# A change to a kernel

A Trainium2 kernel in Tile. Each change is traced through the code before it is run; then its result is given, and at the end why.

## The inputs

From the reference program:

~~~python
D_MODEL = 1024
BATCH = 1
SEQ = 1024
DEPTH = 1
DEC_BATCH = 8
DEC_SEQ = 8
PAST_LEN = 4096
PAGE_SIZE = 128
SSM_CH = 16
SSM_WIDTH = D_MODEL
SSM_GROUPS = SSM_WIDTH // SSM_CH
SSM_STATE = 64
HEAD_DIM = 64
HEADS_PER_GROUP = D_MODEL // 128
WINDOWS = (128, 512, 2048)
DILATIONS = (1, 4, 16)
N_ATTN_GROUPS = len(WINDOWS)
ATTN_WIDTH = N_ATTN_GROUPS * HEADS_PER_GROUP * HEAD_DIM
ATTN_OUT = HEADS_PER_GROUP * HEAD_DIM
PROJ_WIDTH = SSM_WIDTH + 3 * ATTN_WIDTH + 2 * D_MODEL
PEER_HEADS = 8
PEER_TOPK = 16
N_KEYS = 128
N_EXPERTS = N_KEYS * N_KEYS
PEER_HALF = 128
TOKEN_BLOCK = 128
EPS = 1e-6
kernel_name = "hybrid_s5_dilated_peer_decode_step"
~~~

The reference program's inputs, by name, type and shape:

~~~text
x_prompt: float32 [1, 1024, 1024]
x_sample: float32 [8, 8, 1024]
state_ssm_re: float32 [1, 8, 64, 64]
state_ssm_im: float32 [1, 8, 64, 64]
cache_kv_w128: float32 [1, 8, 128, 2, 8, 64]
cache_kv_w512: float32 [1, 8, 512, 2, 8, 64]
cache_kv_w2048: float32 [1, 8, 2048, 2, 8, 64]
g_mix: float32 [1, 1024]
w_in: float32 [1, 1024, 7680]
lam_re: float32 [1, 64, 64]
lam_im: float32 [1, 64, 64]
log_dt: float32 [1, 64]
b_re: float32 [1, 64, 64, 16]
b_im: float32 [1, 64, 64, 16]
c_re: float32 [1, 64, 16, 64]
c_im: float32 [1, 64, 16, 64]
d_skip: float32 [1, 64, 16]
w_glu_a: float32 [1, 1024, 1024]
w_glu_b: float32 [1, 1024, 1024]
w_attn_proj: float32 [1, 512, 1024]
w_out: float32 [1, 1024, 1024]
g_ffn: float32 [1, 1024]
w_qp: float32 [1, 1024, 2048]
sub_keys: float32 [1, 8, 2, 128, 128]
u_tab: float32 [1, 16384, 1024]
v_tab: float32 [1, 16384, 1024]
g_final: float32 [1024]
~~~

## The kernel

This version passes the check below. Parts that the changes do not touch are left out, as marked.

~~~python
from contextlib import ExitStack
import concourse.bass as bass
import concourse.tile as tile
from concourse import mybir
F32 = mybir.dt.float32
F32R = mybir.dt.float32r
I32 = mybir.dt.int32
U32 = mybir.dt.uint32
AF = mybir.ActivationFunctionType
ALU = mybir.AluOpType
AX = mybir.AxisListType
PSUM = bass.MemoryType.PSUM
DRAM = bass.MemoryType.DRAM
D = 1024
NEG = -1.0e30
LO = -3.0e38
DIL = (1, 4, 16)
EPS = 1e-6
NP, NT = (576, 512), (512, 576)
SPLITS = {512: ((0, 512),), 576: ((0, 288), (288, 576))}
TILES = {512: (0, 128, 256, 384), 576: (0, 128, 256, 384, 448)}
RATE = 1.9
WB = 3
# ... lines 24 to 35 stand in the diff
LOOK_AT = tuple(sum(LOOK_N[:i]) for i in range(4))
class Prog:
    def __init__(self, tc, a, stop=None):
        self.tc, self.nc, self.a, self.stop = tc, tc.nc, a, stop
        self.marks = []
        self.sides, self.inside, self.last = {}, False, None
    def mark(self, name):
        n = [i.name for i in self.nc.cur_bb.bb.instructions[-1:]]
        self.marks.append((name, int(n[0].split("-")[1]) + 1 if n else 0))
    def mm(self, out, lhsT, rhs, **kw):
        self.last = self.nc.tensor.matmul(out, lhsT=lhsT, rhs=rhs, **kw)
    def beside(self, name, gen, rate):
        self.sides[name] = [gen, rate, 0.0]
    def pace(self, name, rate):
        if name in self.sides:
            self.sides[name][1] = rate
    def tick(self, us):
        if self.inside:
            return
        for name in list(self.sides):
            s = self.sides[name]
            s[2] += us * s[1]
            while s[2] > 0 and name in self.sides:
                c = self.step(name)
                if name == "ahead":
                    us += c
    def step(self, name):
        s = self.sides[name]
        self.inside = True
        at = self.marks[-1][0]
        self.mark(name)
        c = next(s[0], None)
        self.mark(at)
        self.inside = False
        if c is None:
            del self.sides[name]
        else:
            s[2] -= c
        return c or 0.0
    def drain(self, name):
        while name in self.sides:
            c = self.step(name)
            if name == "ahead" and "gather" in self.sides:
                s = self.sides["gather"]
                s[2] += c * s[1]
                while s[2] > 0:
                    self.step("gather")
    def run_all(self, gen):
        for c in gen:
            self.tick(c)
    def after(self, inst):
        self.tc.add_manual_dep(inst.ins, self.last.ins.name, mybir.DependencyInfo(mybir.DependencyClass.NoSync, mybir.DependencyReason.DATA),
                               reason="pace")
        return inst
    def load_piece(self, src, n=1024, view=None):
        nc, wp = self.nc, self.wp
        raw = wp.tile([128, n], F32, name="wraw", tag="wraw", bufs=3)
# ... lines 93 to 99 left out
        return self.ps.tile([128, 512], F32, name="mm", tag="mm", bufs=5)
    def trt(self):
        return self.ps.tile([128, 512], F32, name="tr", tag="tr", bufs=2)
    def gemm_t(self, srcs, x, tiles, evac):
        nc = self.nc
        xh, xl = x
        p2 = [self.load_piece(s) for s in srcs]
        for ti, c0 in enumerate(tiles):
            ps = self.mmt()
            n = 0
            for dp in range(2):
                h, l = p2[dp]
                for d in range(4):
                    k = dp * 4 + d
                    w = slice(d * 256, d * 256 + 256)
                    for st, mv in ((xh, h), (xh, l), (xl, h)):
                        self.mm(ps[:, :256], st[:, k, c0:c0 + 128], mv[:, w], start=n == 0, stop=n == 23)
                        n += 1
            evac(ti, ps)
            yield 2.6
    def gemm_f(self, src, x, splits, nd=8, get=None):
        nc = self.nc
        xh, xl = x
        h, l = self.load_piece(src, nd * 128)
        out = []
        for c0, c1 in splits:
            ps = get() if get else self.mmt()
            n = 0
            for d in range(nd):
                w = slice(d * 128, d * 128 + 128)
                for st, mv in ((h, xh), (h, xl), (l, xh)):
                    self.mm(ps[:, :c1 - c0], st[:, w], mv[:, d, c0:c1], start=n == 0, stop=n == nd * 3 - 1)
                    n += 1
            out.append(ps)
        self.tick(0.64 * nd)
        return out
    def split(self, dh, dl, src, scale=1.0):
        nc = self.nc
        if scale == 1.0:
            nc.scalar.copy(dh, src)
            nc.vector.tensor_sub(dl, src, dh.bitcast(F32))
# ... lines 141 to 150 stand in the diff
        nc.vector.scalar_tensor_tensor(xn, xt, ss[:, 2:3], g[:rows], op0=ALU.mult, op1=ALU.mult)
        return xn
    def rsqrt(self, ss):
        v = self.nc.vector
        x, y, t = ss[:, 1:2], ss[:, 2:3], ss[:, 3:4]
        v.tensor_scalar(x, ss[:, 0:1], 1.0 / D, EPS, op0=ALU.mult, op1=ALU.add)
        v.tensor_scalar(t.bitcast(I32), x.bitcast(I32), 1, None, op0=ALU.logical_shift_right)
        v.tensor_copy(y, t.bitcast(I32))
# ... lines 159 to 165 stand in the diff
    def to_t(self, xn, rows, x, c0):
        nc = self.nc
        for b in range(2):
            ps = self.trt()
            v = ps.rearrange("p (d t) -> p d t", d=4)
            for d in range(4):
                k = (b * 4 + d) * 128
                nc.tensor.transpose(v[:, d, :rows], xn[:rows, k:k + 128], self.ident[:rows, :rows])
            self.split(x[0][:, b * 4:b * 4 + 4, c0:c0 + rows], x[1][:, b * 4:b * 4 + 4, c0:c0 + rows], v[:, :, :rows])
    def constants(self, cp):
        nc = self.nc
        self.ident = cp.tile([128, 128], F32, name="ident")
        nc.vector.memset(self.ident, 1.0)
        nc.gpsimd.affine_select(self.ident, self.ident, pattern=[[-1, 128]], compare_op=ALU.is_equal, fill=0.0,
                                base=0, channel_multiplier=1)
        self.mask = []
        for ty in range(2):
            m = cp.tile([128, 256], F32, name=f"mask{ty}")
            nc.vector.memset(m, 0.0)
            pv, cu = m[:, :128], m[:, 128:]
            nc.gpsimd.affine_select(cu, cu, pattern=[[-1, 128]], compare_op=ALU.is_ge, fill=NEG, base=0,
                                    channel_multiplier=1)
            if ty == 0:
                nc.gpsimd.affine_select(pv, pv, pattern=[[1, 128]], compare_op=ALU.is_ge, fill=NEG, base=0,
                                        channel_multiplier=-1)
            else:
                for x in (pv, cu):
                    nc.gpsimd.affine_select(x, x, pattern=[[-32, 4], [0, 32]], compare_op=ALU.is_ge, fill=NEG,
                                            base=0, channel_multiplier=1)
                    nc.gpsimd.affine_select(x, x, pattern=[[32, 4], [0, 32]], compare_op=ALU.is_ge, fill=NEG,
                                            base=31, channel_multiplier=-1)
            self.mask.append(m)
        self.io113 = cp.tile([128, sum(LOOK_N)], F32, name="io113")
        for o, m in zip(LOOK_AT, LOOK_MAX):
            at = 0
            for p in range(m):
                nb = m // (p + 1)
                nc.gpsimd.iota(self.io113[:, o:o + nb], pattern=[[1, nb]], base=at, channel_multiplier=0,
                               allow_small_or_imprecise_dtypes=True)
                at += 16 // (p + 1)
# ... lines 206 to 215 stand in the diff
            cp = es.enter_context(tc.tile_pool(name="consts", bufs=1))
            dp = self.dp = es.enter_context(tc.tile_pool(name="dram", bufs=1, space=DRAM))
            self.ps = es.enter_context(tc.tile_pool(name="ps", bufs=1, space=PSUM))
            self.wp = es.enter_context(tc.tile_pool(name="wp", bufs=1))
            self.cp = cp
            self.constants(cp)
            d = lambda n, s: dp.tile(s, F32, name=n)
            self.scr = []
            for h in range(2):
                self.scr.append(dict(
                    u=d(f"u_scr{h}", [NP[h], D]), q=d(f"q_scr{h}", [3, 128, 4, 512]), k=d(f"k_scr{h}", [3, 512, 512]),
# ... lines 227 to 240 left out
    def phases(self, es):
        tc, nc = self.tc, self.nc
        with tc.tile_pool(name="xp0", bufs=1) as xp, tc.tile_pool(name="pj0", bufs=1) as pj:
            x = self.xtiles(0, xp)
            self.run_all(self.inputs(0, x, pj))
            self.mark("proju0")
            self.run_all(self.project_u(0, x, pj))
            self.mark("setup")
            self.ssm_setup()
            self.sample_masks()
            self.mark("ssm0")
            self.ssm(0)
            self.mark("proj0")
# ... lines 254 to 260 stand in the diff
        self.peer_keys(0)
        self.pace("ahead", FILL[4])
# ... lines 263 to 270 stand in the diff
        self.mark("keys1")
# ... lines 272 to 279 stand in the diff
        yield from self.project(1, x, pj)
    def exp(self, pool, x, n):
        nc = self.nc
        v = nc.vector
        t = lambda nm, dt=F32: pool.tile([128, n], dt, name=nm, tag="exp" + nm, bufs=2)
        k, r, p = t("k"), t("r"), t("p")
        magic = 12582912.0
        v.tensor_scalar(k, x, 1.4426950408889634, magic, op0=ALU.mult, op1=ALU.add)
# ... lines 288 to 302 left out
    def ssm_setup(self):
        tc, nc, a = self.tc, self.nc, self.a
        v = nc.vector
        with tc.tile_pool(name="ssmset", bufs=1) as sp:
# ... lines 307 to 393 left out
            for hf in range(2):
                gs = slice(hf * 32, hf * 32 + 32)
                V = sp.tile([128, 32, 8, 16], F32, name="V", tag="V", bufs=1)
# ... lines 397 to 412 left out
                for j in range(8):
# ... lines 414 to 417 left out
                    st = sp.tile([128, 4, 128], F32, name="pst", tag="pst", bufs=2)
# ... lines 419 to 421 left out
                for j in range(8):
                    g0 = hf * 32 + 4 * j
                    ps = self.trt()
                    pv = ps.rearrange("p (g x) -> p g x", g=4)[:16]
# ... lines 426 to 428 left out
                    st = sp.tile([16, 4, 128], F32, name="kst", tag="kst", bufs=2)
# ... lines 430 to 434 left out
    def xtiles(self, h, xp):
        return xp.tile([128, 8, NP[h]], F32R, name="xnH"), xp.tile([128, 8, NP[h]], F32R, name="xnL")
    def inputs(self, h, x, xl):
# ... lines 438 to 440 left out
        g = xl.tile([128, D], F32, name="gmix")
        nc.sync.dma_start(g, a["g_mix"].to_broadcast([128, D]))
        for i in range(len(TILES[NP[h]])):
            rows = 128 if i < 4 else 64
            xt = xl.tile([128, D], F32, name="xt", tag="xt", bufs=nb)[:rows]
            nc.sync.dma_start(xt, a["xp"][h * 512 + i * 128:h * 512 + (i + 1) * 128] if i < 4 else a["xs"])
            xn = self.rms(xl, xt, g, bufs=nb)
            self.to_t(xn, rows, x, i * 128)
            yield 1.0
# ... lines 450 to 478 stand in the diff
            o = pj.tile([128, 256], F32, name="po", tag="po", bufs=4)
            rows = slice(0, 128) if ti < 4 else slice(64, 128)
            nc.scalar.copy(o[rows], ps[rows, :256])
            d = dst[ti * 128:(ti + 1) * 128, cols] if ti < 4 else dst_s[:, cols]
            nc.sync.dma_start(d, o[rows])
        return evac
    def project_u(self, h, x, pj):
# ... lines 486 to 490 left out
    def project(self, h, x, pj):
# ... lines 492 to 522 left out
        for g, n in enumerate((128, 512, 1024)):
# ... lines 524 to 528 left out
            if h == 0:
                nc.sync.dma_start(a[f"kvs{g}"][:, 0, :], self.ks[g])
                nc.sync.dma_start(a[f"kvs{g}"][:, 1, :], self.vs[g])
    def ssm(self, h):
        tc, nc, a, s = self.tc, self.nc, self.a, self.scr[h]
        sm = h == 0
        nk = 64 + 8 * sm
        ng = 8 if h else 16
        v = nc.vector
        with tc.tile_pool(name=f"ssm{h}", bufs=1) as sp:
# ... lines 539 to 545 stand in the diff
            else:
                v.tensor_copy(X[:, o], self.hfin)
            urow = s["u"].rearrange("(k t) c -> k t c", t=8)
            for q in range(64 // ng):
                uk = big("uk")[:nk].rearrange("k (s c) -> k s c", s=8)
                nc.sync.dma_start(uk, urow[:, :, q * 16 * ng:(q + 1) * 16 * ng])
                ug = big("ug")[:nk].rearrange("k (g s c) -> k g s c", g=ng, s=8)
                nc.scalar.copy(ug, uk[:, ::-1, :].rearrange("k s (g c) -> k g s c", g=ng))
                P = big("P").rearrange("p (g n) -> p g n", g=ng)
                nc.sync.dma_start(P, self.Pd[:, q * ng:q * ng + ng])
                for j0 in range(0, ng, 4):
# ... lines 557 to 562 left out
                    ps = self.trt()
                    pv = ps[:, :4 * nk].rearrange("p (g k) -> p g k", g=4)
                    for j in range(4):
                        self.mm(pv[:, j, :], P[:, j0 + j, :], U[:, g0 + j, :], start=True, stop=True)
                    nc.scalar.copy(X[:, o + 1:o + 65, g0:g0 + 4].rearrange("p k g -> p g k"), pv[:, :, nk - 64:])
                    if sm:
                        nc.scalar.copy(X[:, 73:81, g0:g0 + 4].rearrange("p k g -> p g k"), pv[:, :, 0:8])
                self.tick(SSMT[0])
            a8 = sp.tile([128, 8, 2, 64], F32, name="a8")
# ... lines 572 to 589 stand in the diff
            for i in range(1, 8):
                step(xv[:, i], xv[:, i - 1], one, [128, 8, 64])
                self.tick(SSMT[1])
# ... lines 593 to 601 stand in the diff
            else:
                v.tensor_copy(self.hfin, X[:, 72])
                step(X[:, 73:81], X[:, 0:8], one, [128, 8, 64])
                nc.sync.dma_start(a["ssm_s"], X[:, 73:81])
            hrow = [self.scr[i]["hs"].rearrange("(k t) c -> k t c", t=8) for i in range(2)]
            for q in range(64 // ng):
                M = big("M").rearrange("p (g x) -> p g x", g=ng)
                nc.sync.dma_start(M, self.Mx[:, q * ng:q * ng + ng, :])
                Q = big("Q").rearrange("p (g x) -> p g x", g=ng)
                nc.sync.dma_start(Q, self.Qd[:, q * ng:q * ng + ng, :])
                Y = big("Y")[:nk].rearrange("k (t c) -> k t c", t=8)
                for j0 in range(0, ng, 4):
                    ps = self.trt()
                    pv = ps[:nk].rearrange("k (g x) -> k g x", g=4)
                    for j in range(4):
                        gl = j0 + j
# ... lines 618 to 622 left out
                cols = slice(q * 16 * ng, (q + 1) * 16 * ng)
                if sm:
                    nc.sync.dma_start(hrow[1][0:8, :, cols], Y[0:8])
                    nc.sync.dma_start(hrow[0][:, :, cols], Y[8:72])
                else:
                    nc.sync.dma_start(hrow[1][8:72, :, cols], Y)
                self.tick(SSMT[2])
    def nat(self, x, g, i):
        if g == 0:
            return x[..., i * 128:(i + 1) * 128]
        if g == 1:
            return x[..., i:512:4]
        return None
# ... lines 636 to 706 stand in the diff
        hps = slice(2 * hf, 2 * hf + 2)
        cols = slice(256 * hf, 256 * hf + 256)
        kT = ap.tile([128, 2, (4 + 4 * h) * 128], F32, name="kT", tag="kT", bufs=2)
        V = ap.tile([128, 4 + 4 * h, 256], F32, name="V", tag="V", bufs=2)
        q = ap.tile([128, 2, 512], F32, name="q", tag="q", bufs=2)
        ctx.update(kT=kT, V=V, q=q)
        nc.sync.dma_start(q, s["q"][g, :, hps])
        def load(dst, src, j0, step):
            sl = dst[:, j0:j0 + 3 * step + 1:step, :]
# ... lines 716 to 719 left out
            else:
                sv = src.rearrange("(l i r) f -> r l i f", i=4, r=4)
# ... lines 722 to 724 left out
        if h:
            sa = self.scr[0]
# ... lines 727 to 734 left out
        for i in range(4):
# ... lines 736 to 744 left out
            ps = self.trt()
            for hp in range(2):
                nc.tensor.transpose(ps[:, hp * 128:(hp + 1) * 128], kn[:, hp * 128:(hp + 1) * 128], self.ident)
            nc.scalar.copy(kT[:, :, own[i] * 128:(own[i] + 1) * 128], ps[:, :256].rearrange("p (a k) -> p a k", a=2))
            if h == 0:
                nc.sync.dma_start(self.kT[g, :, hps, i * 128:(i + 1) * 128], kT[:, :, own[i] * 128:(own[i] + 1) * 128])
    def attn_scores(self, h, ap, ctx, i, stat):
        nc = self.nc
        v = nc.vector
        g, hf, kT, q = ctx["g"], ctx["hf"], ctx["kT"], ctx["q"]
# ... lines 755 to 761 stand in the diff
            for h2 in range(2):
                rows = slice(h2 * 64, h2 * 64 + 64)
                pv = pss[h2][:, hp * 256:hp * 256 + nk]
                self.mm(pv, q[rows, hp, i * 128:(i + 1) * 128], kT[rows, hp, k0:k0 + nk], start=True, stop=True)
        for h2 in range(2):
            for hp in range(2):
                pv = pss[h2][:, hp * 256:hp * 256 + nk]
                hd = 2 * hp + h2
                v.tensor_tensor_reduce(sm[:, hd, 256 - nk:], pv, mask[:, 256 - nk:], 1.0, LO,
                                       ALU.add, ALU.max, stat[:, i, 0, 4 * hf + hd:4 * hf + hd + 1])
        v.tensor_scalar(stat[:, i, 2, 4 * hf:4 * hf + 4], stat[:, i, 0, 4 * hf:4 * hf + 4], -0.125, None, op0=ALU.mult)
        for hd in range(4):
            c = slice(4 * hf + hd, 4 * hf + hd + 1)
            nc.scalar.activation(sm[:, hd, 256 - nk:], sm[:, hd, 256 - nk:], AF.Exp, scale=0.125,
                                 bias=stat[:, i, 2, c], accum_out=stat[:, i, 1, c])
        self.tick(ATICK)
    def attend(self, h, ap, ctx, i, oT):
        nc = self.nc
        v = nc.vector
        g, hf, V, sm = ctx["g"], ctx["hf"], ctx["V"], ctx[i]
        hps = slice(2 * hf, 2 * hf + 2)
        k0 = ctx["k0"][i]
        nk = (ctx["own"][i] + 1) * 128 - k0
        po = self.mmt()
        js = range(2 if nk == 256 else 1)
        for hp in range(2):
            ps = self.trt()
            for h2 in range(2):
                for j in js:
                    c = 256 - nk + j * 128
                    nc.tensor.transpose(ps[:, (h2 * 2 + j) * 128:(h2 * 2 + j + 1) * 128],
                                        sm[:, 2 * hp + h2, c:c + 128], self.ident)
            pt = ap.tile([128, 512], F32, name="pt", tag="pt", bufs=3)
            copy = nc.scalar.copy if hp else v.tensor_copy
            if nk == 256:
                copy(pt, ps)
            else:
                w = lambda x: x.rearrange("p (a b k) -> p a b k", a=2, b=2)[:, :, 0, :]
                copy(w(pt), w(ps))
            for j in js:
                for h2 in range(2):
                    rows = slice(h2 * 64, h2 * 64 + 64)
                    self.mm(po[rows, hp * 128:(hp + 1) * 128],
                            V[:, k0 // 128 + j, (2 * hp + h2) * 64:(2 * hp + h2 + 1) * 64],
                            pt[:, (h2 * 2 + j) * 128:(h2 * 2 + j + 1) * 128], start=j == 0, stop=j == len(js) - 1)
        pov = po[:, :256].rearrange("p (a t) -> p a t", a=2)
        if g < 2:
            nc.scalar.copy(self.nat(oT[g][:, hps], g, i), pov)
        else:
            for hp in range(2):
                nc.scalar.copy(oT[g][:, 2 * hf + hp].rearrange("p (l r) -> p r l", r=16)[:, 4 * i:4 * i + 4, :],
                               pov[:, hp].rearrange("p (r l) -> p r l", r=4))
        self.tick(ATICK)
    def sample_masks(self):
        tc, nc = self.tc, self.nc
        v = nc.vector
        with tc.tile_pool(name="sm", bufs=1) as sp:
# ... lines 819 to 877 left out
    def sample_attention(self, sp):
# ... lines 879 to 953 left out
        def values(bp, sc):
            vn = sp.tile([128, 3, 512], F32, name="vn", tag="vn", bufs=1)[:16]
            nc.sync.dma_start(vn, self.vs[:, bp * 16:(bp + 1) * 16, :].rearrange("g t f -> t g f"))
            S = sp.tile([128, 432], F32, name="S", tag="S", bufs=1)
# ... lines 958 to 978 left out
            for c in range(16):
# ... lines 980 to 982 left out
                for qd in range(4):
                    cols = slice(qd * 32, qd * 32 + 32)
# ... lines 985 to 994 left out
            for h2 in range(2):
                rows = slice(h2 * 64, h2 * 64 + 64)
                src = ps[rows, :128].rearrange("p (b a h t) -> p b a h t", b=2, a=4, h=2)
                nc.scalar.copy(oa[rows, :, bp * 16:bp * 16 + 16].rearrange("p a (b t) -> p b a t", b=2), src[:, :, :, h2, :])
        for bp in range(4):
            sc = yield from scores(bp)
            values(bp, sc)
            yield 16.0
        nc.sync.dma_start(self.oa, oa)
    def glu(self, h, attn, mix):
# ... lines 1005 to 1011 stand in the diff
                t = gp.tile([128, D], F32, name="hsn", tag="hsn", bufs=1 + h)[:rows]
                nc.sync.dma_start(t, s["hs"][u0 + i * 128:u0 + (i + 1) * 128] if i < 4 else s["hs"][0:64])
                self.to_t(t, rows, hs, i * 128)
            for f in range(8):
                tg = gp.tile([128, 2, NT[h]], F32, name="tg", tag="tg", bufs=2)
                nc.sync.dma_start(tg[:, 0], s["sg"][f])
                nc.sync.dma_start(tg[:, 1], s["sg"][8 + f])
                tb = gp.tile([128, NT[h]], F32, name="tb", tag="tb", bufs=2)
                for ps, (c0, c1) in zip(self.gemm_f(a["w_b"][f], hs, SPLITS[NT[h]]), SPLITS[NT[h]]):
                    nc.scalar.activation(tb[:, c0:c1], ps[:, :c1 - c0], AF.Tanh, scale=0.5)
                for ps, (c0, c1) in zip(self.gemm_f(a["w_a"][f], hs, SPLITS[NT[h]]), SPLITS[NT[h]]):
                    v.scalar_tensor_tensor(tb[:, c0:c1], tb[:, c0:c1], 1.0, ps[:, :c1 - c0], op0=ALU.add, op1=ALU.mult)
                v.scalar_tensor_tensor(tb, tg[:, 0], 1.0, tb, op0=ALU.add, op1=ALU.mult)
                for ps, (c0, c1) in zip(self.gemm_f(a["w_ap"][f], attn, SPLITS[NT[h]], nd=4), SPLITS[NT[h]]):
# ... lines 1026 to 1047 stand in the diff
        nt = NT[h]
# ... lines 1049 to 1069 stand in the diff
                self.pace(*(("gather", RATES[2]) if h else ("ahead", FILL[2])))
                sv = [kp.tile([128, 16, 16], F32, name=f"sv{i}") for i in range(ntl)]
                si = [kp.tile([128, 16, 16], U32, name=f"si{i}") for i in range(ntl)]
                for c in range(16):
                    qp = kp.tile([128, nt], F32, name="qp", tag="qp", bufs=2)
                    keys = kp.tile([128, 128], F32, name="keys", tag="keys", bufs=3)
# ... lines 1076 to 1090 stand in the diff
                self.pace(*(("gather", RATES[3]) if h else ("ahead", FILL[3])))
                for i in range(ntl):
                    rows = 128 if i < 4 else 64
                    self.choose(kp, h, i, rows, sv[i], si[i], self.io113)
                    self.tick(30.0)
                    if h == 0 and i == GO[0]:
                        self.beside("gather", self.gather(), GO[1])
# ... lines 1098 to 1101 left out
            if h:
                self.mark("dense")
                self.pace("gather", RATES[4])
                dn = es2.enter_context(tc.tile_pool(name="dn", bufs=1, side="right"))
                acc = self.dense(dn, da, x)
# ... lines 1107 to 1112 stand in the diff
        v.max_index(oi[:, 0:8], o[:, 0:8], src)
        v.match_replace(rest, o[:, 0:8], src, LO)
        v.max(o[:, 8:16], rest)
        v.max_index(oi[:, 8:16], o[:, 8:16], rest)
    def choose(self, kp, h, i, rows, sv, si, io):
        nc = self.nc
        v = nc.vector
        R = rows
        sif = kp.tile([128, 8, 2, 16], F32, name="sif", tag="sif", bufs=1)[:R]
        v.tensor_copy(sif, si[:R].rearrange("t (h p) k -> t h p k", p=2))
# ... lines 1123 to 1138 left out
        for hh in range(8):
            rest = kp.tile([128, 50], F32, name="rest2", tag="rest2", bufs=3)[:R]
            self.top16(best[:, hh], pos[:, hh], cand[:, hh], rest)
        posf = kp.tile([128, 8, 16], F32, name="posf", tag="posf", bufs=2)[:R]
        v.tensor_copy(posf, pos)
        eid = kp.tile([128, 8, 16], F32, name="eid", tag="eid", bufs=2)[:R]
        for q in range(8):
            o, n = LOOK_AT[q // 2], LOOK_N[q // 2]
            ks = slice(2 * q, 2 * q + 2)
            eq = kp.tile([128, 8, 2, 50], F32, name="eq", tag="eq", bufs=2 - h)[:R, :, :, :n]
            sh = [R, 8, 2, n]
# ... lines 1150 to 1156 stand in the diff
        z = kp.tile([128, 8], F32, name="gz", tag="gz", bufs=2)[:R]
        v.tensor_reduce(z, gate, axis=AX.X, op=ALU.add)
        v.reciprocal(z, z)
        pool, nb = (kp, 2) if h else (self.cp, 4)
        gf = pool.tile([128, 128], F32, name="gf", tag="gf", bufs=nb)
        v.tensor_mul(gf[:R].rearrange("t (h k) -> t h k", h=8), gate, z.unsqueeze(2).to_broadcast([R, 8, 16]))
        ef = pool.tile([128, 128], F32, name="ef", tag="ef", bufs=nb)
        v.tensor_copy(ef[:R], eid.rearrange("t h k -> t (h k)"))
        self.peer[h, i] = (gf, ef)
    def gates(self, kp, i, rows, between):
# ... lines 1167 to 1169 left out
        R = rows
# ... lines 1171 to 1176 left out
        ps = self.trt()
# ... lines 1178 to 1200 left out
        for ps, (c0, c1) in zip(self.gemm_f(a["uT"][i], x, SPLITS[576], get=self.trt), SPLITS[576]):
# ... lines 1202 to 1254 left out
        for _ in range(LAST):
# ... lines 1256 to 1266 left out
    def dense_out(self, acc):
        tc, nc, a = self.tc, self.nc, self.a
        v = nc.vector
        with tc.tile_pool(name="fin", bufs=1) as fp:
            g = fp.tile([128, D], F32, name="gfin")
            nc.sync.dma_start(g, a["g_final"].to_broadcast([128, D]))
            for i in range(5):
                R = 128 if i < 4 else 64
                r0 = 512 + i * 128
                x3 = fp.tile([128, D], F32, name="x3", tag="x3", bufs=2)[:R]
                nc.sync.dma_start(x3, self.x2[r0:r0 + R])
                for b in range(2):
                    ps = self.mmt()
# ... lines 1280 to 1286 stand in the diff
        self.strips = gp.tile([128, NS, 2, 63], F32, name="strips")
        nc.gpsimd.memset(self.strips, 0.0)
        yield RATE
        self.gw = {}
# ... lines 1291 to 1302 left out
    def gather_u(self, i):
        nc, a, gp = self.nc, self.a, self.gp
        v = nc.vector
        gf, ef = self.peer[0, i]
        xn = gp.tile([128, D], F32, name="gxn", tag="gxn", bufs=1)
# ... lines 1308 to 1310 left out
        ps = self.trt()
# ... lines 1312 to 1317 left out
            row = gp.tile([128, D], F32, name="row", tag="row", bufs=RB)
# ... lines 1319 to 1332 left out
        ps = self.trt()
# ... lines 1334 to 1338 left out
        nc, a, gp = self.nc, self.a, self.gp
        v = nc.vector
        wT, eT = self.gw[i]
        for hf in range(2):
# ... lines 1343 to 1347 left out
                    row = gp.tile([128, D], F32, name="row", tag="row", bufs=RB)
# ... lines 1349 to 1370 left out
            x3 = gp.tile([128, D], F32, name="x3", tag="row", bufs=RB)[:64]
            nc.sync.dma_start(x3, self.x2[r0:r0 + 64])
            sh = gp.tile([64, 512], F32, name="sh", tag="sh", bufs=1)
# ... lines 1374 to 1426 left out
    sp = r["ssm_p"].reshape(2, 64, 64).transpose(0, 2, 1).reshape(2, 1, 1, 64, 64)
# ... lines 1428 to 1450 left out
~~~

## The check

Each version is built for the chip and then run in the instruction-level simulator with its race detector on. The run must end, and the outputs must be finite and agree with the reference within bounds. A version can fail by a data race, a semaphore race, a deadlock, NaN or inf, wrong values, a read of memory that it has not written, or a refusal by the build. The simulator fills memory that was never written with NaN and refuses most reads of bytes that still belong to an earlier tile. Tile gives a tile its slot at its first write; tiles of one tag take their slots in the order in which the code first writes them, while other ready work may be reordered; a deadlock over slots is found when the kernel is built.

## Change 1, to the kernel above

~~~diff
--- before.py
+++ after.py
@@ -24,12 +24,12 @@
 AB = 7
 LAST = 0
 ATICK = 2.8
-LAG, SMB = 1, 3
-FILL = (1.1, 2.0, 0.0, 0.9, 1.5)
+LAG, SMB = 1, 4
+FILL = (1.1, 1.5, 0.0, 0.8, 1.5)
 RATES = (0.7, 1.1, 0.8, 0.5, 0.9)
 RB = 8
-GO = (0, 0.3, 0.8)
-SSMT = (4.0, 1.5, 4.0)
+GO = (0, 0.2, 0.4)
+SSMT = (1.0, 3.0, 4.0)
 NS = 3
 LOOK_MAX = (4, 8, 12, 16)
 LOOK_N = tuple(sum(m // (p + 1) for p in range(m)) for m in LOOK_MAX)
@@ -141,10 +141,10 @@
         else:
             nc.scalar.mul(dh, src, scale)
             nc.vector.scalar_tensor_tensor(dl, src, scale, dh.bitcast(F32), op0=ALU.mult, op1=ALU.subtract)
-    def rms(self, pool, xt, g, tag="xn", bufs=2):
+    def rms(self, pool, xt, g, tag="xn", bufs=2, xpool=None):
         nc = self.nc
         rows = xt.shape[0]
-        xn = pool.tile([128, D], F32, name="xn", tag=tag, bufs=bufs)[:rows]
+        xn = (xpool or pool).tile([128, D], F32, name="xn", tag=tag, bufs=bufs)[:rows]
         ss = pool.tile([128, 4], F32, name="ss", tag="ss", bufs=4)[:rows]
         nc.scalar.activation(xn, xt, AF.Square, accum_out=ss[:, 0:1])
         self.rsqrt(ss)
@@ -159,7 +159,7 @@
         v.tensor_scalar(y, y, -1.0, 1597463007.0, op0=ALU.mult, op1=ALU.add)
         v.tensor_copy(t.bitcast(I32), y)
         v.tensor_copy(y, t)
-        for _ in range(4):
+        for _ in range(3):
             v.tensor_mul(t, y, y)
             v.scalar_tensor_tensor(t, t, -0.5, x, op0=ALU.mult, op1=ALU.mult)
             v.scalar_tensor_tensor(y, t, 1.5, y, op0=ALU.add, op1=ALU.mult)
@@ -206,10 +206,12 @@
                 o += nb
         self.i128 = cp.tile([128, 128], F32, name="i128")
         nc.gpsimd.iota(self.i128, pattern=[[1, 128]], base=0, channel_multiplier=0, allow_small_or_imprecise_dtypes=True)
-        self.sel = cp.tile([8, 4, 128], F32, name="sel")
+        self.sel = cp.tile([128, 4, 128], F32, name="sel")
         nc.vector.memset(self.sel, 1.0)
-        nc.gpsimd.affine_select(self.sel, self.sel, pattern=[[-2, 4], [-1, 2], [0, 64]], compare_op=ALU.is_equal,
-                                fill=0.0, base=0, channel_multiplier=1)
+        for r in range(4):
+            x = self.sel[r * 32:r * 32 + 8]
+            nc.gpsimd.affine_select(x, x, pattern=[[-2, 4], [-1, 2], [0, 64]], compare_op=ALU.is_equal, fill=0.0, base=0,
+                                    channel_multiplier=1)
     def run(self):
         tc, nc, a = self.tc, self.nc, self.a
         with ExitStack() as es:
@@ -254,7 +256,6 @@
             self.run_all(self.project(0, x, pj))
         if self.stop == "project":
             return
-        self.es1 = ExitStack()
         self.mix(0)
         self.mark("keys0")
         self.gp = es.enter_context(tc.tile_pool(name="gp", bufs=1))
@@ -263,8 +264,6 @@
         self.pace("gather", GO[2])
         self.mark("ssm1")
         self.ssm(1)
-        self.drain("ahead")
-        self.es1.close()
         if self.stop == "phase1a":
             return
         self.mix(1)
@@ -272,8 +271,11 @@
         self.peer_keys(1)
         self.mark("rest")
         self.drain("gather")
+    def right(self, name):
+        es = ExitStack()
+        return es, es.enter_context(self.tc.tile_pool(name=name, bufs=1, side="right"))
     def ahead(self):
-        xp, pj = (self.es1.enter_context(self.tc.tile_pool(name=n, bufs=1, side="right")) for n in ("xp1", "pj1"))
+        xp, pj = self.ahd1
         x = self.xtiles(1, xp)
         yield from self.inputs(1, x, pj)
         yield from self.project_u(1, x, pj)
@@ -450,29 +452,39 @@
     def mix(self, h):
         tc, nc = self.tc, self.nc
         nt = NT[h]
+        if h == 0:
+            self.attn_ahead(0)
         with tc.tile_pool(name=f"at{h}", bufs=1) as ap:
             attn = (ap.tile([128, 4, nt], F32R, name="atH"), ap.tile([128, 4, nt], F32R, name="atL"))
             self.mark(f"attn{h}")
             if h == 0:
-                with tc.tile_pool(name="sa", bufs=1, side="right") as sp:
+                with tc.tile_pool(name="sa", bufs=1) as sp:
                     self.beside("samples", self.sample_attention(sp), FILL[0])
                     self.attention(h, attn)
                     self.drain("samples")
-                self.beside("ahead", self.ahead(), 0.0)
             else:
                 self.pace("gather", RATES[0])
-                self.attention(h, attn)
                 oa = ap.tile([128, 4, 64], F32, name="oa")
                 nc.sync.dma_start(oa, self.oa)
                 self.split(attn[0][:, :, 512:], attn[1][:, :, 512:], oa)
+                self.attention(h, attn)
+                self.pace("gather", RATES[1])
             with tc.tile_pool(name=f"mx{h}", bufs=1) as mp:
                 mix = (mp.tile([128, 8, nt], F32R, name="mixH"), mp.tile([128, 8, nt], F32R, name="mixL"))
-                if h:
-                    self.pace("gather", RATES[1])
                 self.mark(f"glu{h}")
                 self.glu(h, attn, mix)
+                if h == 0:
+                    self.es1 = ExitStack()
+                    self.ahd1 = [self.es1.enter_context(tc.tile_pool(name=n, bufs=1, side="right")) for n in ("xp1", "pj1")]
+                    self.beside("ahead", self.ahead(), 0.0)
                 self.mark(f"wout{h}")
-                self.w_out(h, mix)
+                self.espx, px = self.right(f"px{h}")
+                self.xf = (px.tile([128, 8, nt], F32R, name="x2H"), px.tile([128, 8, nt], F32R, name="x2L"))
+                self.esx2, xp = self.right(f"x2p{h}")
+                g = xp.tile([128, D], F32, name="gffn")
+                nc.sync.dma_start(g, self.a["g_ffn"].to_broadcast([128, D]))
+                x2 = self.w_out(h, mix, xp)
+        self.x2sb = xp, g, x2
     def evac_to(self, pj, dst, dst_s, cols):
         nc = self.nc
         def evac(ti, ps):
@@ -539,7 +551,7 @@
             U = sp.tile([128, 64, nk], F32, name="U")
             o = 8 * sm
             X = sp.tile([128, 65 + 2 * o, 64], F32, name="X")
-            big = lambda nm: sp.tile([128, 128 * ng], F32, name=nm, tag="big", bufs=5)
+            big = lambda nm: sp.tile([128, 128 * ng], F32, name=nm, tag="big", bufs=5 - h)
             if sm:
                 nc.sync.dma_start(X[:, 0:8], a["h0"].rearrange("p (b g) -> p b g", b=8))
                 v.memset(X[:, o], 0.0)
@@ -572,18 +584,22 @@
             nc.sync.dma_start(a8, self.a8)
             lo, hi = slice(0, 64), slice(64, 128)
             def step(c, p, a, sh):
-                n = 64 * sh[1] if len(sh) == 3 else 64 if len(sh) == 2 else 896
-                t1, t2 = (sp.tile([128, 1024], F32, name="st", tag="st", bufs=2)[:, :n] for _ in range(2))
+                n = 64 * sh[1] if len(sh) == 3 else 64 if len(sh) == 2 else 448
+                t1, t2 = (sp.tile([128, 512], F32, name="st", tag="st", bufs=2)[:, :n] for _ in range(2))
                 if len(sh) == 3:
                     t1, t2 = (t.rearrange("p (x g) -> p x g", g=64) for t in (t1, t2))
                 if len(sh) == 4:
-                    t1, t2 = (t.rearrange("p (x y g) -> p x y g", x=8, g=16) for t in (t1, t2))
+                    t1, t2 = (t.rearrange("p (x y g) -> p x y g", x=8, g=8) for t in (t1, t2))
                 w = lambda x: x.to_broadcast([x.shape[0]] + sh[1:])
                 v.tensor_mul(t1, w(p), w(a[0]))
                 v.tensor_mul(t2[lo], w(p[hi]), w(a[1][hi]))
                 v.tensor_mul(t2[hi], w(p[lo]), w(a[1][lo]))
                 v.tensor_add(c, c, t1)
-                v.tensor_add(c, c, t2)
+                self.last = v.tensor_add(c, c, t2)
+            if h:
+                self.drain("ahead")
+                self.es1.close()
+                self.attn_ahead(1)
             xv = X[:, o + 1:o + 65].rearrange("p (j i) g -> p i j g", i=8)
             xb = X[:, o:o + 64].rearrange("p (j i) g -> p j i g", i=8)
             one = [a8[:, 0, x].unsqueeze(1) for x in range(2)]
@@ -593,9 +609,9 @@
             for j in range(8):
                 step(X[:, o + 8 * j + 8], X[:, o + 8 * j], [a8[:, 7, x] for x in range(2)], [128, 64])
                 self.tick(SSMT[1])
-            for gs in range(0, 64, 16):
-                g = slice(gs, gs + 16)
-                step(xb[:, :, 1:8, g], xb[:, :, 0:1, g], [a8[:, None, 0:7, x, g] for x in range(2)], [128, 8, 7, 16])
+            for gs in range(0, 64, 8):
+                g = slice(gs, gs + 8)
+                step(xb[:, :, 1:8, g], xb[:, :, 0:1, g], [a8[:, None, 0:7, x, g] for x in range(2)], [128, 8, 7, 8])
                 self.tick(SSMT[1])
             if not sm:
                 nc.sync.dma_start(a["ssm_p"], X[:, 64])
@@ -636,71 +652,85 @@
     def attention(self, h, attn):
         tc, nc, a, s = self.tc, self.nc, self.a, self.scr[h]
         v = nc.vector
-        with tc.tile_pool(name=f"an{h}", bufs=1) as ap:
-            oT = [ap.tile([128, 4, 512], F32, name=f"oT{g}") for g in range(3)]
-            st = [ap.tile([8, 2, 512], F32, name=f"st{g}") for g in range(3)]
-            ctx = []
-            for g in range(3):
-                if g == 0:
-                    own = [i + (1 if h else 0) for i in range(4)]
-                    prev = [own[i] - 1 if own[i] > 0 else None for i in range(4)]
-                else:
-                    own = [2 * i + 1 if h else i for i in range(4)]
-                    prev = [2 * i if h else None for i in range(4)]
-                k0 = [(own[i] if prev[i] is None else prev[i]) * 128 for i in range(4)]
-                for hf in range(2):
-                    ctx.append(dict(g=g, hf=hf, own=own, k0=k0, step=2 if (g and h) else 1))
+        with tc.tile_pool(name=f"an{h}", bufs=1) as an:
+            al, ctx = self.al, self.actx
+            oT = [an.tile([128, 4, 512], F32, name=f"oT{g}") for g in range(3)]
+            st = [an.tile([128, 2, 128], F32, name=f"st{g}") for g in range(3)]
             def finish(n):
                 c = ctx[n // 4]
                 g = c["g"]
-                self.attend(h, ap, c, n % 4, oT)
+                self.attend(h, al, c, n % 4, oT)
                 if n % 8 != 7:
                     return
                 for j in range(2):
-                    ps = self.trt()
+                    pv = self.trt()[:, :128]
                     for i in range(4):
-                        self.mm(ps[:8, i * 128:(i + 1) * 128], stats[g][:, i, j, :], self.ident, start=True, stop=True)
-                    r = DIL[g]
-                    v.tensor_copy(st[g][:, j].rearrange("p (l r) -> p r l", r=r),
-                                  ps[:8, :].rearrange("p (r l) -> p r l", r=r))
+                        x = stats[g][:, i, j, :]
+                        for r in range(4):
+                            if g == 1:
+                                if i == r:
+                                    self.mm(pv[r * 32:r * 32 + 32, :], x, self.ident, start=True, stop=True, tile_position=(0, r * 32))
+                                continue
+                            m, o = ((self.ident[:, r::4], pv[:, i * 32:i * 32 + 32]) if g == 0 else
+                                    (self.ident[:, r * 32:r * 32 + 32], pv[:, i::4]))
+                            self.mm(o[r * 32:r * 32 + 32], x, m, start=True, stop=True, tile_position=(0, r * 32))
+                    v.tensor_copy(st[g][:, j], pv)
             stats = {}
-            self.attn_load(h, ap, ctx[0])
+            es = ExitStack()
+            self.sp = es.enter_context(tc.tile_pool(name=f"as{h}", bufs=1))
             for n in range(24):
                 c = ctx[n // 4]
                 if n % 8 == 0:
-                    stats[c["g"]] = ap.tile([128, 4, 3, 8], F32, name="stat", tag="stat", bufs=2)
+                    x = stats[c["g"]] = al.tile([128, 4, 3, 32], F32, name="stat", tag="stat", bufs=2)
+                    v.memset(x, 1.0)
                 if n % 4 == 1 and n < 20:
-                    self.attn_load(h, ap, ctx[n // 4 + 1])
-                self.attn_scores(h, ap, c, n % 4, stats[c["g"]])
+                    self.attn_load(h, al, ctx[n // 4 + 1])
+                self.attn_scores(h, al, c, n % 4, stats[c["g"]])
                 if n >= LAG:
                     finish(n - LAG)
             for n in range(24 - LAG, 24):
                 finish(n)
+            es.close()
+            self.esal.close()
             add = v.tensor_add
-            mx = ap.tile([128, 512], F32, name="mx", tag="pt", bufs=3)[:8]
-            z = ap.tile([128, 512], F32, name="z", tag="pt", bufs=3)[:8]
-            t = ap.tile([128, 512], F32, name="t", tag="pt", bufs=3)[:8]
-            v.tensor_max(mx, st[0][:, 0], st[1][:, 0])
-            v.tensor_max(mx, mx, st[2][:, 0])
+            mx, z, t = (an.tile([128, 128], F32, name=n) for n in ("mx", "z", "t"))
+            m = [st[g][:, 0] for g in range(3)]
+            v.tensor_max(mx, m[0], m[1])
+            v.tensor_max(mx, mx, m[2])
             for g in range(3):
-                v.tensor_sub(st[g][:, 0], st[g][:, 0], mx)
-                nc.scalar.activation(st[g][:, 0], st[g][:, 0], AF.Exp, scale=0.125)
-                if g == 0:
-                    v.tensor_mul(z, st[g][:, 0], st[g][:, 1])
-                else:
-                    v.tensor_mul(t, st[g][:, 0], st[g][:, 1])
-                    v.tensor_add(z, z, t)
+                v.tensor_sub(m[g], m[g], mx)
+                nc.scalar.activation(m[g], m[g], AF.Exp, scale=0.125)
+                v.tensor_mul(t if g else z, m[g], st[g][:, 1])
+                if g:
+                    add(z, z, t)
             v.reciprocal(z, z)
             for g in range(3):
-                v.tensor_mul(st[g][:, 0], st[g][:, 0], z)
+                v.tensor_mul(m[g], m[g], z)
             for hp in range(4):
                 for g in range(3):
                     ps = self.mmt()
-                    nc.tensor.matmul(ps, lhsT=self.sel[:, hp, :], rhs=st[g][:, 0], start=True, stop=True)
+                    for r in range(4):
+                        q = slice(r * 32, r * 32 + 8)
+                        nc.tensor.matmul(ps[:, r::4], lhsT=self.sel[q, hp, :], rhs=st[g][q, 0], start=True, stop=True,
+                                         tile_position=(r * 32, 0))
                     v.tensor_mul(oT[g][:, hp], oT[g][:, hp], ps)
                 add(oT[0][:, hp], oT[0][:, hp], oT[1][:, hp])
                 add(oT[0][:, hp], oT[0][:, hp], oT[2][:, hp])
                 self.split(attn[0][:, hp, 0:512], attn[1][:, hp, 0:512], oT[0][:, hp])
+    def attn_ahead(self, h):
+        self.esal, self.al = self.right(f"al{h}")
+        self.actx = []
+        for g in range(3):
+            if g == 0:
+                own = [i + (1 if h else 0) for i in range(4)]
+                prev = [own[i] - 1 if own[i] > 0 else None for i in range(4)]
+            else:
+                own = [2 * i + 1 if h else i for i in range(4)]
+                prev = [2 * i if h else None for i in range(4)]
+            k0 = [(own[i] if prev[i] is None else prev[i]) * 128 for i in range(4)]
+            for hf in range(2):
+                self.actx.append(dict(g=g, hf=hf, own=own, k0=k0, step=2 if (g and h) else 1))
+        self.attn_load(h, self.al, self.actx[0])
     def attn_load(self, h, ap, ctx):
         nc, s = self.nc, self.scr[h]
         g, hf, own, step = ctx["g"], ctx["hf"], ctx["own"], ctx["step"]
@@ -755,7 +785,7 @@
         mask = self.mask[1 if g == 2 else 0]
         k0 = ctx["k0"][i]
         nk = (ctx["own"][i] + 1) * 128 - k0
-        sm = ap.tile([128, 4, 256], F32, name="sm", tag="sm", bufs=SMB)
+        sm = self.sp.tile([128, 4, 256], F32, name="sm", tag="sm", bufs=SMB)
         ctx[i] = sm
         pss = [self.mmt(), self.mmt()]
         for hp in range(2):
@@ -1005,7 +1035,7 @@
         tc, nc, a, s = self.tc, self.nc, self.a, self.scr[h]
         v = nc.vector
         u0 = 64 * h
-        with tc.tile_pool(name=f"gl{h}", bufs=1) as gp:
+        with tc.tile_pool(name=f"gl{h}", bufs=1, side="right") as gp:
             hs = (gp.tile([128, 8, NT[h]], F32R, name="hsH"), gp.tile([128, 8, NT[h]], F32R, name="hsL"))
             for i in range(len(TILES[NT[h]])):
                 rows = 128 if i < 4 else 64
@@ -1026,22 +1056,25 @@
                     v.scalar_tensor_tensor(tg[:, 1, c0:c1], tg[:, 1, c0:c1], 1.0, ps[:, :c1 - c0], op0=ALU.add, op1=ALU.mult)
                 v.scalar_tensor_tensor(tb, tb, 0.5, tg[:, 1], op0=ALU.mult, op1=ALU.add)
                 self.split(mix[0][:, f], mix[1][:, f], tb, 0.5)
-    def w_out(self, h, mix):
-        tc, nc, a = self.tc, self.nc, self.a
-        v = nc.vector
-        with tc.tile_pool(name=f"wo{h}", bufs=1) as op:
-            for b in range(4):
-                cols = slice(b * 256, b * 256 + 256)
-                def evac(ti, ps):
-                    rows = slice(0, 128) if ti < 4 else slice(64, 128)
-                    r0 = h * 512 + ti * 128 if ti < 4 else 0
-                    src = a["xp"][r0:r0 + 128, cols] if ti < 4 else a["xs"][:, cols]
-                    xr = op.tile([128, 256], F32, name="xr", tag="xr", bufs=4)
-                    nc.sync.dma_start(xr[rows], src)
-                    v.tensor_add(xr[rows], xr[rows], ps[rows, :256])
-                    d0 = r0 if ti < 4 else 1024
-                    nc.sync.dma_start(self.x2[d0:d0 + (128 if ti < 4 else 64), cols], xr[rows])
-                self.run_all(self.gemm_t([a["w_out"][b, i] for i in range(2)], mix, TILES[NT[h]], evac))
+    def w_out(self, h, mix, xp):
+        nc, a = self.nc, self.a
+        v = nc.vector
+        x2 = []
+        for i in range(len(TILES[NT[h]])):
+            x2.append(xp.tile([128, D], F32, name=f"x2{i}"))
+            r0 = h * 512 + i * 128
+            nc.sync.dma_start(*((x2[i], a["xp"][r0:r0 + 128]) if i < 4 else (x2[i][64:128], a["xs"])))
+        for b in range(4):
+            cols = slice(b * 256, b * 256 + 256)
+            def evac(ti, ps):
+                rows = slice(0, 128) if ti < 4 else slice(64, 128)
+                o = x2[ti][rows, cols]
+                v.tensor_add(o, o, ps[rows, :256])
+                if b == 3:
+                    r0 = h * 512 + ti * 128 if ti < 4 else 1024
+                    nc.sync.dma_start(self.x2[r0:r0 + (128 if ti < 4 else 64)], x2[ti][rows])
+            self.run_all(self.gemm_t([a["w_out"][b, i] for i in range(2)], mix, TILES[NT[h]], evac))
+        return x2
     def peer_keys(self, h):
         tc, nc, a = self.tc, self.nc, self.a
         v = nc.vector
@@ -1049,21 +1082,17 @@
         ntl = len(TILES[NT[h]])
         es2 = ExitStack()
         self.pace(*(("gather", RATES[2]) if h else ("ahead", FILL[1])))
-        with tc.tile_pool(name=f"px{h}", bufs=1) as px, ExitStack() as es:
-            x = (px.tile([128, 8, nt], F32R, name="x2H"), px.tile([128, 8, nt], F32R, name="x2L"))
-            with tc.tile_pool(name=f"pl{h}", bufs=1) as xl:
-                g = xl.tile([128, D], F32, name="gffn")
-                nc.sync.dma_start(g, a["g_ffn"].to_broadcast([128, D]))
-                for i in range(ntl):
-                    rows = 128 if i < 4 else 64
-                    r0 = h * 512 + i * 128 if i < 4 else 1024
-                    xt = xl.tile([128, D], F32, name="xt", tag="xt", bufs=2)[:rows]
-                    nc.sync.dma_start(xt, self.x2[r0:r0 + rows])
-                    xn = self.rms(xl, xt, g)
-                    if h == 0:
-                        nc.sync.dma_start(self.xn2[r0:r0 + rows], xn)
-                    self.to_t(xn, rows, x, i * 128)
-                    self.tick(4.0)
+        x, (xp, g, x2) = self.xf, self.x2sb
+        with ExitStack() as es:
+            for i in range(ntl):
+                rows = 128 if i < 4 else 64
+                r0 = h * 512 + i * 128 if i < 4 else 1024
+                xn = self.rms(xp, x2[i][128 - rows:], g[128 - rows:], "wraw", 3, self.wp)
+                if h == 0:
+                    nc.sync.dma_start(self.xn2[r0:r0 + rows], xn)
+                self.to_t(xn, rows, x, i * 128)
+                self.tick(4.0)
+            self.esx2.close()
             if h:
                 da = es.enter_context(tc.tile_pool(name="da", bufs=1))
             with tc.tile_pool(name=f"pk{h}", bufs=1, side="right") as kp:
@@ -1076,15 +1105,17 @@
                     nc.sync.dma_start(keys, a["keys"][:, c])
                     for ps, (c0, c1) in zip(self.gemm_f(a["w_qp"][c], x, SPLITS[NT[h]]), SPLITS[NT[h]]):
                         nc.scalar.copy(qp[:, c0:c1], ps[:, :c1 - c0])
+                    pvs = []
                     for i in range(ntl):
                         rows = 128 if i < 4 else 64
                         if i % 4 == 0:
                             ps = self.trt()
-                        pv = ps[:rows, (i % 4) * 128:(i % 4) * 128 + 128]
-                        self.mm(pv, qp[:, i * 128:i * 128 + rows], keys, start=True, stop=True)
-                        o, oi = sv[i][:rows, c], si[i][:rows, c]
+                        pvs.append(ps[:rows, (i % 4) * 128:(i % 4) * 128 + 128])
+                        self.mm(pvs[i], qp[:, i * 128:i * 128 + rows], keys, start=True, stop=True)
+                    for i in range(ntl):
+                        rows = 128 if i < 4 else 64
                         rest = kp.tile([128, 128], F32, name="rest", tag="rest", bufs=3)[:rows]
-                        self.top16(o, oi, pv, rest)
+                        self.top16(sv[i][:rows, c], si[i][:rows, c], pvs[i], rest)
                     self.tick(6.0)
                     if h and c % 2:
                         self.early(da, x)
@@ -1107,6 +1138,7 @@
         if h:
             self.dense_out(acc)
             es2.close()
+        self.espx.close()
     def top16(self, o, oi, src, rest):
         v = self.nc.vector
         v.max(o[:, 0:8], src)
@@ -1150,7 +1182,7 @@
             v.tensor_tensor(eq, posf[:, :, ks, None].to_broadcast(sh), io[:R, None, None, o:o + n].to_broadcast(sh),
                             op=ALU.is_equal)
             v.tensor_mul(eq, eq, cid[:, :, None, o:o + n].to_broadcast(sh))
-            v.tensor_reduce(eid[:, :, ks], eq, axis=AX.X, op=ALU.add)
+            self.last = v.tensor_reduce(eid[:, :, ks], eq, axis=AX.X, op=ALU.add)
         gate = kp.tile([128, 8, 16], F32, name="gate", tag="gate", bufs=2)[:R]
         v.tensor_sub(gate, best, best[:, :, 0:1].to_broadcast([R, 8, 16]))
         nc.scalar.activation(gate, gate, AF.Exp)
@@ -1280,7 +1312,7 @@
                     for k in range(4):
                         nc.tensor.transpose(ps[:R, k * 128:(k + 1) * 128], acc[:, b * 4 + k, i * 128:i * 128 + R], self.ident)
                     v.tensor_add(x3[:, b * 512:(b + 1) * 512], x3[:, b * 512:(b + 1) * 512], ps[:R])
-                xn = self.rms(fp, x3, g)
+                xn = self.rms(fp, x3, g, "wraw", 3, self.wp)
                 nc.sync.dma_start(a["yp"][r0:r0 + R] if i < 4 else a["ys"], xn)
     def gather(self):
         nc, gp = self.nc, self.gp
~~~

### Trace

1. The diff, hunk by hunk.
- Constants: `SMB` 3→4 (slots of tag `sm`), pacing values.
- `rms`: `xn` may come from `xpool`; `ss` stays in `pool`.
- `rsqrt`: Newton steps 4→3.
- `sel`: [8,4,128]→[128,4,128], four GpSimd selects at partitions 0, 32, 64, 96.
- `phases`, `right`, `ahead`: pool lifetimes move; `drain("ahead")` moves into `ssm(1)`.
- `mix`: `attn_ahead(0)`, pools `px`, `x2p` on the right, `gffn` load moved.
- `ssm`: `big` bufs `5 - h`, `st` [128,512], last scan in groups of 8.
- `attention`: `stat` [128,4,3,32], `st` [128,2,128], tiled matmuls into `tr` and `mm` PSUM tiles.
- `attn_scores`: `sm` from pool `as{h}`. `glu`: pool side.
- `w_out`: `x2` tiles stay in SBUF.
- `peer_keys`: `rms` on `x2[i][128 - rows:]`, `xn` in tag `wraw`; matmuls before `top16`.
- `choose`: `self.last`. `dense_out`: `xn` in tag `wraw`.

2. `rsqrt`. The seed 1597463007 − (bits>>1) is a few percent off. Each step squares the error: about 2e-3, 5e-6, then fp32 rounding. Three steps suffice.

3. `ssm`. `step` sizes: [128,8,64] gives n = 512, [128,64] gives 64, [128,8,7,8] gives 8·7·8 = 448, all within 512. For h=1 tag `big` has 4 slots. First loop: `uk`, `ug`, `P`; `uk` is released after the copy to `ug`. Second loop: `M`, `Q`, `Y`. Three printed tiles per trip fit four slots; lines 557–562 and 618–622 are left out.

4. Statistics transposes in `finish`. `stat` is memset to 1.0, so columns 8..31 are written before they serve as `lhsT` [128,32]. For g=0, i=0, r=0 the output is partitions 0..31, columns 0..31; for i=3, r=3 partitions 96..127, columns 96..127. For g=2 the output is `pv[:, i::4]`, 32 columns. All operands start at partition 0, so the row position 0 holds, and the column position r·32 equals the output's start partition. These are column tiles on disjoint quadrants of one bank, each with `start=True, stop=True`. A later start clears bits and leaves data, and nothing accumulates. All 128×128 elements of `pv` are written before the copy. The filler rows give m = exp(0) = 1, z = 3, finite.

5. Token order. Group r, column c must mean token 4c + r, since the final output is `ps[:, r::4]`. g=0: tile i, ident column r+4c' is token 128i + 4c' + r, stored at column 32i + c': agrees. g=1: tile i holds tokens `i:512:4`, stored in group r = i: agrees. g=2: row r·32 + l of tile i is token 16l + 4i + r by the `oT` copy in `attend`, stored at column 4l + i, which is token 4(4l+i) + r. The three layouts match.

6. The weight broadcast. `ps = self.mmt()` is one [128,512] fp32 tile, one 2 KiB bank. Four matmuls follow with `lhsT=self.sel[q, hp, :]`, `rhs=st[g][q, 0]`, K = 8, M = 128, N = 128, `tile_position=(r * 32, 0)`. First trip hp=0, g=0: r=0 reads partitions 0..7, r=1 32..39, r=2 64..71, r=3 96..103. Each writes all 128 partitions, columns r, r+4, …, r+508. So four different row tiles write the same bank in all four quadrants. Does anything separate them? They are neighbours on TensorE with no other instruction between them. The Trainium skill, "TensorE: Matmul & The Clock Gate", states that matmuls in distinct row groups run concurrently, starting a few nanoseconds apart; program order of start and end does not prevent overlap. The Trainium skill, "PSUM — Partial Sum Buffer", states that different row tiles may not access one bank at the same time, that software must synchronise them, and that two such writes to one bank and quadrant raise the collision error whatever the columns. Tile gives two TensorE instructions queue order only. The score matmuls in `attn_scores` keep rows 0..63 and 64..127 in separate tiles `pss[h2]`; this loop does not. Finding: a PSUM bank conflict on each of the 12 trips, for h=0 and h=1.

7. `w_out`. `x2[0..3]` are loaded whole; `x2[4]` (h=1, NT = 576, c0 = 448) only in partitions 64..127. `evac` for ti=4 adds `ps[64:128, :256]` there. The store at b=3 follows the four column adds through the tile's dependencies. `dense_out` reads `self.x2[1024:1088]` for i=4, which that store writes.

8. `rms` in `peer_keys`, h=1, i=4: rows = 64. `xt = x2[4][64:]` lies on partitions 64..127, while `xn` and `ss` are `[:64]`, partitions 0..63. `g[128 - rows:]` then `g[:rows]` is partitions 64..127. The final `scalar_tensor_tensor(xn, xt, ss[:, 2:3], g[:rows])` has both tensors starting at 64 and its SBUF pointer scalar at 0. Is that legal? The Trainium skill, "VectorE: DVE Perf Modes", states that the compiler back end compares the start partitions of the SBUF inputs of `scalar_tensor_tensor`, pointer scalar included, and refuses the instruction with NCC_IBIR297 when they differ. The exemption covers a scalar in PSUM only; `ss` comes from the SBUF pool `x2p1`. The `step` products in `ssm` have two inputs on the same half and no pointer scalar, so they are a different case. For h=0 every tile has rows = 128 and the starts are all 0. Finding: this one instruction is refused at build.

9. Tag `wraw` for `xn`: shape [128,1024] fp32 and `bufs` 3 equal those of `load_piece`. Each `xn` is released after `to_t` and its store, none of which needs a later `wraw` tile. Side work enters only at `tick`, after those readers are issued.

10. `pvs`. For h=1, two `tr` tiles (i=0..3 and i=4) are live, equal to `bufs=2`. `tick(6.0)` comes after all `top16` calls, so no side request for `tr` falls between the writes and the reads.

11. Pool order on the right side. `al0` closes in `attention`, before `gl0`. Then `xp1`, `pj1`, `px0`, `x2p0`, and the closes run `x2p0`, `pk0`, `px0`, `es1`: last in, first out. For h=1, `es2.close()` precedes `espx.close()`. `al1` opens inside `ssm1` on the other side. The SBUF total cannot be formed, as many tile lines are left out.

12. Weighing. Two faults stand. The bank conflict of step 6 shows only when the kernel runs. The partition mismatch of step 8 is a static property of one instruction and is met when the version is built for the chip, before any simulation. The forecast is a refusal by the build, with the PSUM conflict as the failure next in line.

Verdict before the run: the build refuses it (chance of passing: 6 in 100).

### Result

The version failed with a data race.

~~~text
PsumBankConflict: PSUM bank conflict (core 0): PE WRITE(mm_8315) and the earlier PE WRITE(mm_8315) both use PSUM bank 6, partitions 0-31, and nothing orders them: the earlier instruction is PE instruction #4958 and engine PE is only synchronized with PE instructions through #4952. PSUM collision: two Tensor Engine matmuls from different row tiles (stationary operands at SBUF partitions 0 and 32, tiling mode 32x128) write the same PSUM bank quadrant (partitions 0-127 and 0-127) without ordering. The PE array runs different row tiles of one tiling mode concurrently; on trn2 this is NRT error 1004 (PSUM_COLLISION) at 4 or more fp32 columns per matmul and silently wrong sums at 1-2 columns.
Prior Instruction I-8316 :  PE Matmult wait:S[DVE_49]>=844 out=[dt.float32@mm_8315_set:[[512, 128], [4, 128]]] in=[dt.float32@st0_5916_set:[[256, 8], [1, 128]], dt.float32@sel_137_set:[[512, 8], [1, 128]]] start_tensor_calc=True stop_tensor_calc=True tile_size=(32, 128) tile_position=(0, 0) 
Current Instruction I-8317 :  PE Matmult out=[dt.float32@mm_8315_set+1:[[512, 128], [4, 128]]] in=[dt.float32@st0_5916_set+8192:[[256, 8], [1, 128]], dt.float32@sel_137_set+16384:[[512, 8], [1, 128]]] start_tensor_calc=True stop_tensor_calc=True tile_size=(32, 128) tile_position=(32, 0) 
~~~

## Trying a fix

Step 6 found this fault. PE instructions I-8316 and I-8317 are its r=0 and r=1 matmuls, at tile positions (0, 0) and (32, 0), both writing `mm_8315` in bank 6. `st0_5916` and `sel_137` are their operands. Each row tile needs its own PSUM tile.

~~~diff
--- before.py
+++ after.py
@@ -709,10 +709,11 @@
             for hp in range(4):
                 for g in range(3):
-                    ps = self.mmt()
                     for r in range(4):
+                        ps = self.mmt()[:, :128]
                         q = slice(r * 32, r * 32 + 8)
-                        nc.tensor.matmul(ps[:, r::4], lhsT=self.sel[q, hp, :], rhs=st[g][q, 0], start=True, stop=True,
+                        nc.tensor.matmul(ps, lhsT=self.sel[q, hp, :], rhs=st[g][q, 0], start=True, stop=True,
                                          tile_position=(r * 32, 0))
-                    v.tensor_mul(oT[g][:, hp], oT[g][:, hp], ps)
+                        o = oT[g][:, hp, r::4]
+                        v.tensor_mul(o, o, ps)
                 add(oT[0][:, hp], oT[0][:, hp], oT[1][:, hp])
                 add(oT[0][:, hp], oT[0][:, hp], oT[2][:, hp])
~~~

Consecutive row tiles now write different banks. A bank returns to TensorE only after the VectorE multiply that waited for its earlier matmul, so reuse is ordered. Each product is read at once, so the five `mm` slots suffice, and `r::4` keeps the token order. Trips grow to 48 multiplies without new SBUF. The remaining risk is the second half, which the run had not reached, including the partition mismatch of step 8, though the build let this version reach the simulator. Chance of passing: 77 in 100.

The patched version passed the check.

The run confirms that separate `mmt()` tiles per row tile clear the message and keep the values; it was not on a chip. The patch cures the fault and keeps the four row-tiled matmuls. It gives up the single 512-column multiply per trip. "Trips grow to 48 multiplies" counts one half: 12 trips of four. The mismatch of step 8 stayed in and did not stop this check. No printed place shows another such write.

## Why change 1 failed

The rule is the one that step 6 took from the PSUM page: different row tiles must not access one bank at once, and software must order them. Before the change one matmul filled each `ps` here, so no second row tile existed. The change fills each `ps` with four matmuls from four row tiles, with only TensorE's queue order between them.

A chip would be harmed: at 128 columns per matmul, page and message both give error 1004 (not run).

The trace in hindsight. Step 6 found the fault; step 8 forecast a refusal that did not come, and step 12 ranked that refusal first. Step 8 concluded "this one instruction is refused at build", and step 12 placed that "before any simulation".

The partitions in step 8 are right: tensors at 64, pointer scalar `ss[:, 2:3]` at 0. The patched version leaves `self.rms(xp, x2[i][128 - rows:], ...)` unchanged, and it passed. The VectorE page gives NCC_IBIR297 as a check of the compiler back end, and this build did not refuse the instruction; the chip's behaviour there is not run.

The trace assumed that this build applies that check, which no printed line shows. Step 6 rested on printed lines and the PSUM page's rule. It should have led.

Step 6's "whatever the columns" is too wide: the page gives the error at 4 or more fp32 columns and silently wrong sums at 1-2.

To carry over. When a change adds matmuls from different row tiles, whether `tile_position` names them or the operands' start partitions do, check that no two of them in one tiling mode write one bank and quadrant with only queue order between them. Strided or disjoint columns of one bank do not keep them apart. A PSUM tile for each row tile is the simple way, as here. Rank such a fault, which the printed lines fix, above a refusal that depends on whether the build applies a back-end check.
